# A change to a kernel

A Trainium2 kernel in raw Bass. Each change is traced through the code before it is run; then its result is given, and at the end why.

## The inputs

From the reference program:

~~~python
D_MODEL = 1024
BATCH = 1
SEQ = 512
DEPTH = 1
RET_HEADS = 4
RET_QK_DIM = 128
RET_V_DIM = 256
MLSTM_HEADS = 4
MLSTM_QK_DIM = 128
MLSTM_V_DIM = 256
CONV_WIDTH = 4
CHUNK = 128
ROPE_BASE = 10000.0
N_GROUPS = 4
EXPERTS_PER_GROUP = 8
N_EXPERTS = N_GROUPS * EXPERTS_PER_GROUP
TOP_K = 2
D_EXPERT = 512
MOE_BLOCK = 128
NORM_EPS = 1e-6
RET_QK = RET_HEADS * RET_QK_DIM
RET_V = RET_HEADS * RET_V_DIM
M_QK = MLSTM_HEADS * MLSTM_QK_DIM
M_V = MLSTM_HEADS * MLSTM_V_DIM
IN_SPLITS = (RET_QK, RET_QK, RET_V, RET_V, M_QK, M_QK, M_V, M_V, MLSTM_HEADS, MLSTM_HEADS, D_MODEL, D_MODEL)
D_IN = RET_QK * 2 + RET_V * 2 + M_QK * 2 + M_V * 2 + MLSTM_HEADS * 2 + D_MODEL * 2
kernel_name = "hybrid_retention_mlstm_hmoe"
_drawn_inputs = setup_inputs
def setup_inputs(seed: int = 0) -> dict:
    key = jax.random.key(seed)
    ks = jax.random.split(key, 24)
    L, D = DEPTH, D_MODEL
    def nrm(k, shape, scale):
        return jax.random.normal(k, shape, jnp.float32) * scale
    return {
        "x": nrm(ks[0], (BATCH, SEQ, D), 1.0),
        "norm_mix_w": 1.0 + nrm(ks[1], (L, D), 0.02),
        "w_in": nrm(ks[2], (L, D, D_IN), D ** -0.5),
        "ret_gn_w": 1.0 + nrm(ks[3], (L, RET_V), 0.02),
        "w_ret_branch": nrm(ks[4], (L, RET_V, D), RET_V ** -0.5),
        "mlstm_conv_w": nrm(ks[5], (L, CONV_WIDTH, 1, 2 * M_QK), CONV_WIDTH ** -0.5),
        "mlstm_conv_b": nrm(ks[6], (L, 2 * M_QK), 0.01),
        "b_igate": nrm(ks[7], (L, MLSTM_HEADS), 0.1),
        "b_fgate": jnp.linspace(3.0, 6.0, MLSTM_HEADS, dtype=jnp.float32)[None, :] + nrm(ks[8], (L, MLSTM_HEADS), 0.1),
        "mlstm_gn_w": 1.0 + nrm(ks[9], (L, M_V), 0.02),
        "w_mlstm_branch": nrm(ks[10], (L, M_V, D), M_V ** -0.5),
        "w_out": nrm(ks[11], (L, D, D), D ** -0.5),
        "norm_ffn_w": 1.0 + nrm(ks[12], (L, D), 0.02),
        "w_group": nrm(ks[13], (L, D, N_GROUPS), D ** -0.5),
        "b_group": nrm(ks[14], (L, N_GROUPS), 0.01),
        "w_expert_router": nrm(ks[15], (L, D, N_EXPERTS), D ** -0.5),
        "b_expert_router": nrm(ks[16], (L, N_EXPERTS), 0.01),
        "w_gate": nrm(ks[17], (L, N_EXPERTS, D, D_EXPERT), D ** -0.5),
        "w_up": nrm(ks[18], (L, N_EXPERTS, D, D_EXPERT), D ** -0.5),
        "w_down": nrm(ks[19], (L, N_EXPERTS, D_EXPERT, D), D_EXPERT ** -0.5),
        "norm_final_w": 1.0 + nrm(ks[20], (D,), 0.02),
    }
def setup_inputs(seed=0):
    import zlib
    import numpy as np
    out = dict(_drawn_inputs(seed))
    spreads = {}
    factors = {'ret_gn_w': 16.858,
     'mlstm_conv_b': 4.263,
     'b_igate': 64.0,
     'mlstm_gn_w': 10.724,
     'b_group': 16.979,
     'b_expert_router': 14.912,
     'norm_final_w': 8.726,
     'norm_ffn_w': 5.019}
    for name, (base, spread) in spreads.items():
        noise = np.random.default_rng([zlib.crc32(name.encode()), seed]).standard_normal(out[name].shape)
        drawn = base * np.exp(spread * noise) if base else spread * noise
        out[name] = jnp.asarray(drawn.astype(out[name].dtype))
    for name, factor in factors.items():
        out[name] = (out[name] * factor).astype(out[name].dtype)
    return out
~~~

## The kernel

This version passes the check below. Parts that the changes do not touch are left out, as marked.

~~~python
import concourse.bass as bass
from concourse import mybir
from contextlib import ExitStack
F32 = mybir.dt.float32
F32R = mybir.dt.float32r
F16 = mybir.dt.float16
I32 = mybir.dt.int32
ALU = mybir.AluOpType
ACT = mybir.ActivationFunctionType
AX = mybir.AxisListType
P = 128
T = 512
D = 1024
TT = T // P
# ... lines 15 to 19 left out
NE, NG, EG = 32, 4, 8
FE = 512
KF = FE // P
CAP = 64
# ... lines 24 to 31 left out
B_RQ, B_RK, B_MQ, B_MK, B_RV, B_MV, B_RG, B_GR, B_GM, B_MO, B_WR, B_WM, B_WO = 0, 1, 2, 3, 4, 6, 8, 10, 12, 14, 16, 18, 20
# ... lines 33 to 49 left out
ML_FIRST = ATTENTION[0]
DECAYS = (9, 10, 11, 12)
DECAY_EXPS = (10, 11, 12, 13)
QUERIES = (12, 13, 15, 20)
HALF = P // 2
LEAD = RING - 1
WAKE = 22
MIX_RAW = 3
MOE_RAW = 22
PAIRS = NE // 2
# ... lines 60 to 65 stand in the diff
K_IDENT = 16
K_RMASK = K_IDENT + P
K_NOTYET = K_RMASK + H * P
K_BEFORE = K_NOTYET + P
K_QDEC = K_BEFORE + P
K_COS = K_QDEC + H * P
K_SIN = K_COS + TT * 64
K_SLOT = K_SIN + TT * 64
K_PRIO = K_SLOT + CAP
K_SELH = K_PRIO + NE
# ... lines 76 to 79 left out
def hybrid_block(nc, x, norm_mix_w, w_in, ret_gn_w, w_ret, conv_w, conv_b, b_i, b_f, mlstm_gn_w, w_mlstm, w_out,
                 norm_ffn_w, w_group, b_group, w_router, b_router, w_gate, w_up, w_down, norm_final_w, consts, out):
    ctx = ExitStack()
    with ctx:
# ... lines 84 to 86 left out
        def sem(name):
            return ctx.enter_context(nc.semaphore(name))
# ... lines 89 to 105 left out
        convx = [at(f"convx{s}", k, [P, 4, 3 + T]) for s, k in enumerate((80, 128))]
# ... lines 107 to 110 left out
        rsg = [at(f"rsg{s}", k, [P, 512]) for s, k in enumerate((194 + K_QDEC * 4 / KB, 194 + K_COS * 4 / KB, 194 + K_RMASK * 4 / KB, 44.0625))]
# ... lines 112 to 122 left out
        raw_moe = [at(f"raw_moe{s}", k, [P, 4, 512]) for s, k in
                   enumerate([64, 72, 0, 8, 16, 24, 80, 88, 144.0625, 152.0625, 104, 120, TOP, TOP + 8, 32, 40, 48, 56, 96, 112, 194.5625, 186.0625])]
# ... lines 125 to 129 left out
        raw_mix = [at(f"raw_mix{s}", k, [P, 4, 512]) for s, k in enumerate((144.0625, 152.0625, 160.0625, 56))]
# ... lines 131 to 151 left out
        wrhot = at("wrhot", 184.0625, [P, 2, 2, TT * NE])
# ... lines 153 to 155 left out
        brt = at("brt", 189.3125, [P, 36])
        rt = at("rt", 189.5625, [P, 8, TT * NE])
# ... lines 158 to 176 left out
        stat = small("stat", [P, 4, 16])
# ... lines 178 to 182 left out
        over = Small.top - 2 * P * 4 / KB
        wk = small("wk", [P, 2, P])
        what = at("what", over, [P, 2, TT, NE], F16)
        lg = at("lg", over + 1, [P, TT, 36])
# ... lines 187 to 195 left out
        onesq = small("onesq", [P, P])
        ones16 = at("ones16", Small.top, [P, P], F16)
        before16 = at("before16", Small.top + 0.25, [P, P], F16)
        hot16 = at("hot16", Small.top + 0.5, [P, TT * NE], F16)
        prio = at("prio", Small.top + 0.75, [P, NE])
        rsq = small("rsq", [P, DV])
        assert Small.top <= TOP and base + (TOP + 16) * KB <= nc.sbuf_usable_end, (Small.top, base, nc.sbuf_usable_end)
        pj = ctx.enter_context(nc.psum_tensor("pj", [P, 4, 512], F32))
        cb = ctx.enter_context(nc.psum_tensor("cb", [P, 4, 512], F32))
        x_dram = nc.dram_tensor("x_scratch", [T, D], F32).ap()
# ... lines 206 to 212 stand in the diff
        pair_used = sem("pairs_used")
        full = [sem(f"bank_full{i}") for i in range(4)]
        free = [sem(f"bank_free{i}") for i in range(4)]
        v_own, a_own, p_own = sem("vector_own"), sem("scalar_own"), sem("pool_own")
        sq_ok, var_ok, root_ok = sem("squares"), sem("variance"), sem("root")
        vT, vC, zero_ok = sem("vectors_turned"), sem("vector_columns"), sem("memsets")
        xs_ok = sem("x_scaled")
        at_ok = sem("slots_ready")
        it_ok, wrt_ok = sem("slot_numbers_ready"), sem("router_weights_ready")
        hT_ps, hTh_ok, hTl_ok = sem("h_turned"), sem("h_heads"), sem("h_tails")
        gwh_ok, gwl_ok, g_ps, grow_a = sem("gate_w_then_h_sum_heads"), sem("gate_w_then_h_sum_tails"), sem("gates_in_psum"), sem("gate_rows_copied")
        f_abs, f_log, grow_ok, gtiny, gcol_ok = (sem(n) for n in (
            "forget_abs", "forget_log", "gate_rows_ready", "gate_columns_in_psum", "gate_columns_ready"))
        gex_in, gex_ok = sem("gate_exponents"), sem("gate_exps")
        gd_out, gb_in, gmix_ok, dt_in, dt_ok, wint_ok = (sem(n) for n in (
            "G_in_dram_then_third_weight_sums_in", "G_broadcast_in", "G_by_head", "decay_exponents", "decay_ready", "inter_weight_ready"))
        rope_ok, rqT_ps, rqT_ok, rkT_ps, rkT_ok = (sem(n) for n in (
            "rotated_then_h_sums", "rq_turned", "rqT_ready", "rk_turned", "rkT_ready"))
        r_s, r_st, r_o, r_out, r_R = (sem(n) for n in ("ret_scores", "ret_masked", "ret_products", "ret_out", "ret_state"))
        conv_a, conv_v, conv_s, mqk_ok, wq_ok = (sem(n) for n in (
            "conv_first_tap", "conv_taps", "conv_sigmoid", "mqk_ready", "weighted_q_ready"))
        m_s, m_st, m_wk, m_o, m_rc, m_C, m_h = (sem(n) for n in (
            "ml_scores", "ml_weighted", "ml_keys", "ml_products", "ml_denominator", "ml_state", "ml_out"))
        gs_ok, ret_ok, mo_v, hm_ok = sem("gate_sigmoids"), sem("ret_gated"), sem("ml_gated"), sem("ml_normed")
        sum_ok = sem("weight_sums_ready")
# ... lines 238 to 244 stand in the diff
        gat, ww_ok, wt_ps, wt_ok, tok_c, now_ok = (sem(n) for n in (
            "gathered", "weights_by_expert", "weights_in_psum", "weight_table_ready", "token_column", "pair_columns"))
        xT_ps, xT_ok, first_used = sem("pair_x_turned"), sem("pair_x_copied"), sem("first_chunks_used")
        g_f, u_f, y_f = sem("gate_full"), sem("up_full"), [sem("y_full_left"), sem("y_full_right")]
        sg_ok, h_ok, ht_ps, hf_ok = (sem(n) for n in ("gate_silu", "inner_ready", "inner_turned", "inner_copied"))
        yh_ok, yl_ok, oh_ok, c_ps, c_add = (sem(n) for n in ("y_heads", "y_tails", "token_hot", "combined", "combined_added"))
        fc_ps, fadd, fin_ok, out_in = (sem(n) for n in ("last_combined", "last_added", "out_ready", "out_stored"))
        past = sem("past_waits")
        block = ctx.enter_context(nc.Block())
        def chunk_of(m):
            n, k = divmod(m, PAIR_CHUNKS)
            return n, k // 4, k % 4 // 2, k % 2
# ... lines 257 to 260 left out
        def place(m):
            return m if m < GUEST else m - 1
        def chunk_at(q):
            return q if q < GUEST else q + 1
        def weights_of(m):
            return guest if m == GUEST else raw_moe[place(m) % MOE_RAW]
        def wait_chunk_used(eng, r, m):
            n, kind, half, a = chunk_of(m)
            if half == 0:
                eng.wait_ge(first_used, r * (6 * PAIRS) + 6 * n + 2 * kind + 2)
            else:
                eng.wait_ge((g_f, u_f, y_f[1])[kind], r * (2 * PAIRS) + 2 * n + 2)
# ... lines 273 to 345 left out
            return rsg[tile][:, :] if FAST[p] == B_RG else msg[:, tile, :]
        def bank_view(p, k):
            return pj[:, k, :].rearrange("p (c n) -> p c n", c=2) if FAST[p] in (B_GR, B_GM, B_MV) else pj[:, k, :]
        def ret_step(n):
            return n % 8 // 2, 2 * (n // 8) + n % 2
        def states_by(n):
            return 6 * (n // 8) + min(n % 8 + 1, 6)
        def mix_k(m):
            return m if m < KD else KD + (m - 4) % KD
        def wait_chunk(eng, r, m):
# ... lines 356 to 361 stand in the diff
        @block.sync
        def _(sp):
            def x_tile(t):
                sp.dma_start(xt[:, t, :], x[0][t * P:(t + 1) * P, :]).then_inc(x_in[t], 16)
            def mix_chunk(n):
                b, half = divmod(n, 2)
                if b < B_WR:
                    w, c0 = w_in[0], IN_COLS[b]
                else:
                    w, c0 = (w_ret, w_mlstm, w_out)[(b - B_WR) // 2][0], 512 * (b % 2)
# ... lines 372 to 375 left out
                elif m >= MIX_RAW:
                    sp.wait_ge(wl_ok, entry(B_WR, 0) + 2 * (m - MIX_RAW) + 2)
                elif m == 1:
# ... lines 379 to 381 left out
                sp.dma_start(raw_mix[slot_of(n)][:, :, :],
                             w[512 * half:512 * (half + 1), c0:c0 + 512].rearrange("(k p) n -> p k n", p=P))\
# ... lines 384 to 428 left out
            for n in range(2 * B_WR, 2 * BLOCKS):
                if n == 2 * B_WM + 2:
                    sp.wait_ge(tr_ps, 2 * KD)
                    sp.dma_start(x2[:, :, :], x[0].rearrange("(t p) d -> p t d", p=P)).then_inc(xr_in, 16)
                    for a in range(2):
                        rows = slice(512 * a, 512 * (a + 1))
                        sp.dma_start(wrt[:, 4 * a:4 * a + 4, 0:NG], w_group[0][rows, :].rearrange("(p k) n -> p k n", k=4)).then_inc(br_in, 16)
                        sp.dma_start(wrt[:, 4 * a:4 * a + 4, NG:36], w_router[0][rows, :].rearrange("(p k) n -> p k n", k=4)).then_inc(br_in, 16)
                        sp.dma_start(nwc[:, 4 * a:4 * a + 4], norm_ffn_w[0][rows].rearrange("(p k) -> p k", k=4)).then_inc(br_in, 16)
                    sp.dma_start(brt[:, 0:NG], b_group[0:1, :].to_broadcast([P, NG])).then_inc(br_in, 16)
                    sp.dma_start(brt[:, NG:36], b_router[0:1, :].to_broadcast([P, NE])).then_inc(br_in, 16)
                mix_chunk(n)
            def moe_chunk(m, r, used):
                n, kind, half, a = chunk_of(m)
                e, q = 2 * n + a, place(m)
                landed = c_in if m == GUEST else moe_in[q % MOE_RAW]
                if used:
                    if m == GUEST:
                        sp.wait_ge(c_add, r * (8 * PAIRS) + 2)
                    elif q >= MOE_RAW:
                        wait_chunk_used(sp, r, chunk_at(q - MOE_RAW))
                    else:
                        wait_chunk_used(sp, r - 1, chunk_at((R_CHUNKS - 2 - q) // MOE_RAW * MOE_RAW + q))
                    sp.sem_inc(past, 1)
                if kind == 2:
                    sp.dma_start(weights_of(m)[:, :, :].rearrange("p (f c) n -> p f (c n)", f=2),
                                 w_down[0][e].rearrange("(a p f) n -> p a f n", a=2, f=2)[:, half, :, :]).then_inc(landed, 16)
# ... lines 456 to 463 stand in the diff
            sp.wait_ge(it_ok, 1)
            moe_chunk(21, 0, False)
            sp.wait_ge(tr_ps, KD)
            moe_chunk(0, 0, False)
            moe_chunk(1, 0, False)
            sp.wait_ge(full[3], full_of(3, B_WO - 1))
            for m in (2, 3, 5, 6):
                moe_chunk(m, 0, False)
            sp.wait_ge(mgl_ok, KD)
            moe_chunk(7, 0, False)
# ... lines 474 to 497 left out
            for n, (t, cols) in enumerate(((0, slice(0, D)), (1, slice(0, D)), (2, slice(0, D)), (3, slice(0, 512)), (3, slice(512, D)))):
# ... lines 499 to 502 left out
        def _(pe):
            def turn(o, i, k=P):
                return nc.tensor.transpose(o, i, kc[0:k, K_IDENT:K_IDENT + k])
            def wake(n):
                for _ in range(n):
                    nc.tensor.matmul(pj[:, 3, 0:P], onesq[:, :], onesq[:, :], start=True, stop=True)
            pe.wait_ge(zero_ok, 1)
            wake(WAKE)
# ... lines 511 to 523 left out
            def mix_half(b, j, half, ah, al):
                s = entry(b, j) % RING
                if half == 0:
                    pe.wait_ge(wl_ok, entry(b, j) + 1)
                if b == 0:
                    pe.wait_ge(hTl_ok, KD * half + 2 * j + 2)
                for i in (2 * half, 2 * half + 1):
# ... lines 531 to 533 left out
                    for kk in range(2):
# ... lines 535 to 539 left out
                        for n, (lhsT, rhs) in enumerate(ops):
# ... lines 541 to 543 left out
                    elif i == 3:
                        m.then_inc(pair_used, 1)
            def ret_scores(i):
# ... lines 547 to 551 left out
                elif i >= 2:
# ... lines 553 to 566 left out
            def ml_scores(i):
# ... lines 568 to 573 left out
                elif i >= 2:
# ... lines 575 to 592 left out
            def turn_out(n):
# ... lines 594 to 596 left out
                elif n >= 4:
# ... lines 598 to 621 left out
            def block_of(b):
                act = (hTh, hTl) if b < B_WR else (retTh, retTl) if b < B_WM else (mixTh, mixTl) if b < B_WO else (mrgTh, mrgTl)
                if b == B_RK:
                    pe.wait_ge(gwl_ok, 2)
                    for k in range(KD):
                        for n, a_ in enumerate((hTh, hTl)):
# ... lines 628 to 672 left out
            def product_half(p, u, s):
# ... lines 674 to 677 left out
                elif u in (U_T1, U_22):
# ... lines 679 to 685 left out
                for v in range(2):
# ... lines 687 to 689 left out
                    for kk in range(2):
                        k = 2 * v + kk
                        for c in range(2 if columns else 1):
# ... lines 693 to 701 left out
                            for n, (lhsT, rhs) in enumerate(ops):
# ... lines 703 to 706 left out
                    elif s == 1:
# ... lines 708 to 730 left out
            def turn_stream(t):
                pe.wait_ge(free[t], free_of(t, BLOCKS - 1))
                for half in range(2):
                    bank = cb[:, 2 * t + half, :] if t < 2 else pj[:, 2 * t + half - TT, :]
                    for k in range(4):
                        m = turn(bank[:, k * P:(k + 1) * P], x2[:, t, 512 * half + k:512 * (half + 1):4])
                    m.then_inc(h2T_ps, 1)
            def logits(u):
# ... lines 739 to 741 left out
                for kk in range(KD // 2):
                    for a in range(2):
                        m = nc.tensor.matmul(cb[a * HALF:(a + 1) * HALF, u, cols], wrt[:, 2 * kk + a, :], h2T[:, 2 * kk + a, cols],
                                             start=kk == 0, stop=kk == KD // 2 - 1)
                        if kk == KD // 2 - 1:
                            m.then_inc(lgT_ps, 1)
            def logit_rows(u):
                pe.wait_ge(lgT_ok, u + 1)
# ... lines 750 to 760 left out
            def stay_awake(n):
                for _ in range(n):
                    nc.tensor.matmul(pj[:, 3, :], kc[:, K_IDENT:K_IDENT + P], x2[:, 0, 0:512], start=True, stop=True)
            stay_awake(6)
            pe.wait_ge(hot_in, 1)
            for t in range(TT + 1):
                for t2 in range(min(t + 1, TT)):
                    m = nc.tensor.matmul(cb[:, 1, t * NE:(t + 1) * NE], (before16 if t2 == t else ones16)[:, :], hot16[:, t2 * NE:(t2 + 1) * NE],
# ... lines 769 to 777 left out
            def gate_or_up(r, n, up, half, first=False):
                N, m = r * PAIRS + n, PAIR_CHUNKS * n + 4 * up + 2 * half
                if not up:
                    pe.wait_ge(xT_ok, N * 2 + (half + 1))
                if half == 0 and not first:
                    pe.wait_ge((sg_ok, h_ok)[up], N)
                wait_chunk(pe, r, m)
                wait_chunk(pe, r, m + 1)
                pe.sem_inc(past, 1)
                for k in range(4):
                    for a in range(2):
                        mm = nc.tensor.matmul(pj[a * CAP:(a + 1) * CAP, up, :], xT[:, 4 * half + k, a * CAP:(a + 1) * CAP],
# ... lines 790 to 795 stand in the diff
                    first = 256 * (f // 2) + f % 2
                    m = turn(cb[:, 1, f * P:(f + 1) * P], sg[:, first:first + 255:2])
                m.then_inc(ht_ps, 1)
            def down(r, n, half, first=False):
                N, m = r * PAIRS + n, PAIR_CHUNKS * n + 8 + 2 * half
                if half == 0:
                    pe.wait_ge(hf_ok, N + 1)
                    if not first:
                        pe.wait_ge(yl_ok, N * 2)
                wait_chunk(pe, r, m)
                wait_chunk(pe, r, m + 1)
                pe.sem_inc(past, 1)
                for n4 in range(4):
                    f, c = (n4 // 2, n4 % 2) if half == 0 else (n4 % 2, n4 // 2)
                    for a in range(2):
                        mm = nc.tensor.matmul(pj[a * CAP:(a + 1) * CAP, 2 + c, :], hf[:, 2 * half + f, a * CAP:(a + 1) * CAP],
                                              weights_of(m + a)[:, 2 * f + c, :], start=half == 0 and f == 0, stop=half == 1 and f == 1)
                        if f == 1 and half == 1:
                            mm.then_inc(y_f[c], 1)
                        elif f == 1 and c == 1:
                            mm.then_inc(first_used, 1)
# ... lines 817 to 829 left out
            def last_pair(r):
                n = PAIRS - 1
                N = r * PAIRS + n
# ... lines 833 to 843 left out
            def token_table(r):
                pe.wait_ge(hot_ok, r + 1)
                for n in range(2 * TT):
                    for a in range(2):
                        m = nc.tensor.matmul(cb[a * CAP:(a + 1) * CAP, 2, 0:PAIRS], at16[:, n // TT, n % TT, :], what[:, n // TT, n % TT, a:NE:2],
# ... lines 849 to 851 left out
            def slot_table(r):
# ... lines 853 to 855 left out
                for n in range(2 * TT):
                    k, t = divmod(n, TT)
                    for a in range(2):
                        m = nc.tensor.matmul(cb[a * CAP:(a + 1) * CAP, 3, 0:NE], at_slot[:, k, t, :], wrhot[:, k, :, t * NE + a:(t + 1) * NE:2],
# ... lines 860 to 862 left out
            def first_gate(r):
                turn_x(r * PAIRS, 0)
                turn_x(r * PAIRS, 1)
                for half in range(2):
                    gate_or_up(r, 0, 0, half, first=True)
            def all_pairs(r):
                N0 = r * PAIRS
                for half in range(2):
                    gate_or_up(r, 0, 1, half, first=True)
                turn_x(N0 + 1, 0)
                turn_h(N0)
                down(r, 0, 0, first=True)
                turn_x(N0 + 1, 1)
                down(r, 0, 1, first=True)
                def pair(n):
                    N = N0 + n
# ... lines 879 to 894 left out
            def last_sum(N):
# ... lines 896 to 898 left out
                pe.wait_ge(c_add, N * 8 + 2)
                pe.wait_ge(oh_ok, N + 1)
                stream(2)
                for g in range(8):
                    if g < 2:
                        pe.wait_ge(yl_ok, N * 2 + (g + 1))
                        pe.sem_inc(past, 1)
                    if g == 4:
                        stream(3)
                    t, c = divmod(g, 2)
# ... lines 909 to 917 stand in the diff
            with pe.If(most < CAP + 1):
                all_pairs(0)
                last_sum(PAIRS - 1)
            with pe.Else():
                with pe.Fori(1, ROUNDS, 1) as r:
                    with pe.If(most > r * CAP):
                        all_pairs(r - 1)
                        combine(r * PAIRS - 1, range(8))
                        token_table(r)
                        slot_table(r)
# ... lines 928 to 933 left out
        def _(act):
            chain = [0]
            def own(ins):
                chain[0] += 1
                ins.then_inc(a_own, 1)
                act.wait_ge(a_own, chain[0])
# ... lines 940 to 944 left out
            def root(n, width, c=0):
                act.wait_ge(var_ok, n + 1)
                nc.scalar.activation(stat[:, 1, c:c + width], stat[:, 0, c:c + width], ACT.Sqrt).then_inc(root_ok, 1)
# ... lines 948 to 955 left out
            def x_square(t):
                act.wait_ge(x_in[t], 16)
# ... lines 958 to 1196 left out
            for u in range(2):
                act.wait_ge(lgT_ps, 2 * u + 2)
                nc.scalar.activation(lgT[:, 256 * u:256 * (u + 1)], cb[:, u, 256 * u:256 * (u + 1)], ACT.Copy).then_inc(lgT_ok, 1)
            nc.scalar.activation(xg[:, :], onesq[:, 0:1].to_broadcast([P, D]), ACT.Copy, scale=0.0).then_inc(zero_ok, 1)
            act.wait_ge(e1_in, 1)
            nc.scalar.activation(rt[:, 5, 0:TT * NG], rt[:, 5, 0:TT * NG], ACT.Exp).then_inc(e1_ok, 1)
            act.wait_ge(e2_in, 1)
            nc.scalar.activation(rt[:, 6, 0:TT], rt[:, 6, 0:TT], ACT.Exp).then_inc(e2_ok, 1)
            def pair(N, last=False, first=False):
# ... lines 1206 to 1208 left out
                if last:
                    nc.scalar.activation(stat[:, 1, 0:TT], stat[:, 0, 0:TT], ACT.Sqrt)
                act.wait_ge(ht_ps, N + 1)
                nc.scalar.activation(hf[:, :, :].rearrange("p f n -> p (f n)"), cb[:, 1, :], ACT.Copy).then_inc(hf_ok, 1)
                if not first:
# ... lines 1214 to 1217 left out
            def all_pairs(r):
                N0 = r * PAIRS
                pair(N0, first=True)
# ... lines 1221 to 1228 left out
            nc.scalar.activation(stat[:, 1, 0:TT], onesq[:, 0:TT], ACT.Silu)
# ... lines 1230 to 1232 left out
            def final_square(t):
                act.wait_ge(*((fadd, 2 * t + 2) if t < 2 else (fc_ps, 2 * t + 2)))
                out_of_use = raw_moe[MOE_RAW - 1 - t // 2][:, 2 * (t % 2):2 * (t % 2) + 2, :]
# ... lines 1236 to 1245 left out
        def _(dve):
            chain = [0]
            def own(ins):
                chain[0] += 1
                ins.then_inc(v_own, 1)
                dve.wait_ge(v_own, chain[0])
            V = nc.vector
            def mix_tail(q):
                dve.wait_ge(wh_ok, q + 1)
                V.tensor_tensor(wl[:, q % RING, :, :], entry_source(q),
                                wh[:, q % RING, :, :].bitcast(F32), ALU.subtract).then_inc(wl_ok, 1)
            def variance(squares, width, dim, c=0):
                V.tensor_scalar(stat[:, 0, c:c + width], squares, 1.0 / dim, EPS, ALU.mult, ALU.add).then_inc(var_ok, 1)
            def inverse_root(n, width, c=0):
                v, s, y, z = (stat[:, a, c:c + width] for a in range(4))
# ... lines 1261 to 1265 left out
                own(V.scalar_tensor_tensor(y, z, 1.5, y, ALU.add, ALU.mult))
# ... lines 1267 to 1269 left out
            def x_scaled(u):
                dve.wait_ge(sq_ok, 2 * u + 2)
                rstd(u, ssq[:, 2 * u:2 * u + 2], 2, D, 2 * u)
                for t in (2 * u, 2 * u + 1):
                    V.tensor_scalar(xs0[:, t, :], xt[:, t, :], stat[:, 2, t:t + 1], None, ALU.mult).then_inc(xs_ok, 1)
            def h_tails(u, ks):
                for k in ks:
                    dve.wait_ge(hTh_ok, KD * u + k // 2 * 2 + 2)
                    part = slice(256 * u, 256 * (u + 1))
                    V.scalar_tensor_tensor(hTl[:, k, part], turned_bank(u, k), vcol[:, k:k + 1], hTh[:, k, part].bitcast(F32),
                                           ALU.mult, ALU.subtract).then_inc(hTl_ok, 1)
# ... lines 1281 to 1292 left out
            for a in range(2):
                dve.wait_ge(gwh_ok, a + 1)
                V.tensor_tensor(wgh[:, :, 64 + 32 * a:64 + 32 * a + H], wgr[:, :, H * a:H * a + H], wgh[:, :, 32 * a:32 * a + H].bitcast(F32), ALU.subtract).then_inc(gwl_ok, 1)
# ... lines 1296 to 1303 left out
            def ret_state(i):
# ... lines 1305 to 1310 left out
                else:
                    V.scalar_tensor_tensor(Rst[:, h, :], Rst[:, h, :], GAMMA[h] ** P, cb[:, 2 + i % 2, 0:DV], ALU.mult, ALU.add).then_inc(r_R, 1)
# ... lines 1313 to 1316 left out
            def ml_state(i):
# ... lines 1318 to 1327 left out
                elif c < TT - 1:
                    V.scalar_tensor_tensor(Cst[:, h, :], Cst[:, h, :], gex[:, 2, i:i + 1], cb[:, 2 + i % 2, P:P + DA], ALU.mult, ALU.add).then_inc(m_C, 1)
            def merged_tail(ct):
                dve.wait_ge(mgh_ok, ct + 1)
                V.tensor_tensor(mrgTl[:, ct, :], mrg[:, ct, :], mrgTh[:, ct, :].bitcast(F32), ALU.subtract).then_inc(mgl_ok, 1)
            def out_tail(n):
                dve.wait_ge(tr_h, n + 1)
                k = mix_k(n)
                V.scalar_tensor_tensor((retTl, mixTl)[k // KD][:, k % KD, :], cb[:, n % 4, :], vcol[:, 8 + k:9 + k],
                                       (retTh, mixTh)[k // KD][:, k % KD, :].bitcast(F32), ALU.mult, ALU.subtract).then_inc(tr_l, 1)
            def forget_sums():
                dve.wait_ge(f_log, 1)
                own(V.scalar_tensor_tensor(grow[:, 1, :], grow[:, 1, :], 0.0, grow[:, 2, :], ALU.min, ALU.subtract))
                for c in range(TT):
                    cs = slice(c * P, (c + 1) * P)
                    m = V.tensor_tensor_scan(grow[:, 2, cs], onesq[0:H, :], grow[:, 1, cs], 0.0, ALU.mult, ALU.add)
                own(m)
                own(V.tensor_tensor(grow[:, 3, :], grow[:, 0, :], grow[:, 2, :], ALU.subtract))
                own(V.memset(mprev[:, 0:1], 0.0))
            def running_max(c):
                cs, end = slice(c * P, (c + 1) * P), (c + 1) * P - 1
                own(V.tensor_tensor_scan(grow[:, 4, cs], grow[:, 3, cs], grow[:, 3, cs], mprev[:, c:c + 1], ALU.max, ALU.max))
                m = V.tensor_tensor(mprev[:, c + 1:c + 2], grow[:, 2, end:end + 1], grow[:, 4, end:end + 1], ALU.add)
# ... lines 1351 to 1354 left out
            def by_head():
                mask = selh[:, 0:H * P:P].unsqueeze(2).to_broadcast([H, H, TT])
                for a, v in enumerate((mprev[:, 0:TT], grow[:, 4, P - 1:T:P])):
                    m = V.tensor_tensor(gmix[:, a, :, :], v.unsqueeze(1).to_broadcast([H, H, TT]), mask, ALU.mult)
                m.then_inc(gmix_ok, 1)
            def gate_exponents():
# ... lines 1361 to 1364 left out
                V.scalar_tensor_tensor(gex[:, 0, :], gcol[:, 1, :], -1.0, gcol[:, 2, :], ALU.mult, ALU.subtract)
                V.tensor_tensor(gex[:, 1, :].rearrange("p (c h) -> p c h", h=H), gcol[:, 0, :].rearrange("p (c h) -> p c h", h=H), last, ALU.subtract)
                V.tensor_tensor(gex[:, 2, :].rearrange("p (c h) -> p c h", h=H), gcol[:, 3, :].rearrange("p (h c) -> p c h", h=H), last, ALU.subtract).then_inc(gex_in, 1)
            def part_tail(n):
# ... lines 1369 to 1372 left out
                V.tensor_tensor(dst[:, :, :], src[:, :, :], head[:, :, :].bitcast(F32), ALU.subtract).then_inc(gwl_ok, 1)
            def weight_sum(p, n, v):
# ... lines 1375 to 1386 left out
                V.tensor_tensor(t, t, quadrant_place(p, term)[:, ks, :], ALU.add).then_inc(sum_ok, 1)
# ... lines 1388 to 1399 left out
            def evict_block(p):
                for i in range(4):
# ... lines 1402 to 1413 left out
                    if p in (B_WO, B_WO + 1):
                        half = slice(512 * (p - B_WO), 512 * (p - B_WO + 1))
# ... lines 1416 to 1418 left out
                        V.tensor_tensor(x2[:, i, half], pj[:, i, :], x2[:, i, half], ALU.add).then_inc(free[i], 1)
                if p in (B_WM, B_WM + 1):
                    for i in range(4):
                        ct = 4 * (p - B_WM) + i
                        dve.wait_ge(free[i], free_of(i, p))
                        V.tensor_tensor(mrg[:, ct, :], mrg[:, ct, :], sgm[:, ct, :], ALU.add).then_inc(mg_ok, 1)
# ... lines 1425 to 1427 left out
            def ml_normed(half, n):
                dve.wait_ge(sq_ok, TT * (n + 2))
                rstd(3 + n, ssq[:, 8 * half:8 * half + 8], 8, DV)
                for t in range(TT):
                    for a in range(2):
                        hv = mva[:, t, 2 * half + a, 0:DV]
                        m = V.tensor_scalar(hv, hv, stat[:, 2, 4 * a + t:4 * a + t + 1], None, ALU.mult)
                m.then_inc(hm_ok, 1)
            def block_of(b):
                if b == B_WM + 1:
                    own(V.memset(ones16[:, :], 1.0))
                    own(V.tensor_copy(before16[:, :], kc[:, K_BEFORE:K_BEFORE + P]))
                    own(V.tensor_copy(prio[:, :], kc[:, K_PRIO:K_PRIO + NE]))
                    V.tensor_copy(iot[:, :], kc[:, K_SLOT:K_SLOT + CAP]).then_inc(it_ok, 1)
                if b == B_WO + 1:
                    dve.wait_ge(br_in, 128)
                    V.tensor_tensor(wrt[:, :, 0:36], wrt[:, :, 0:36], nwc[:, :].unsqueeze(2).to_broadcast([P, KD, 36]), ALU.mult)
                    V.memset(wrt[:, :, 36:HALF], 0.0)
                    V.tensor_tensor(fold[:, :], kc[:, K_IDENT:K_IDENT + HALF], kc[:, K_IDENT + HALF:K_IDENT + P], ALU.add).then_inc(wrt_ok, 1)
                if b == B_MQ:
                    dve.wait_ge(grow_a, 4)
                    own(V.scalar_tensor_tensor(grow[:, 1, :], grow[:, 1, :], bif[:, 1:2], grow[:, 3, :], ALU.add, ALU.add))
                    V.scalar_tensor_tensor(grow[:, 2, :], grow[:, 1, :], -1.0, grow[:, 1, :], ALU.mult, ALU.max).then_inc(f_abs, 1)
                    own(V.tensor_tensor(grow[:, 0, :], grow[:, 0, :], grow[:, 4, :], ALU.add))
                for j in range(4):
# ... lines 1453 to 1475 left out
                    if b in (B_MQ + 1, B_MK + 1):
# ... lines 1477 to 1479 left out
                        for tap in range(3):
                            m = V.scalar_tensor_tensor(dst, convx[n // 4][:, j, tap:tap + T], vcol[:, 32 + 8 * tap + n:33 + 8 * tap + n], dst, ALU.mult, ALU.add)
# ... lines 1482 to 1498 left out
            def decays(j):
                if j == 0:
                    dve.wait_ge(gb_in, 16)
                for c in range(TT):
                    m = V.scalar_tensor_tensor(dT[:, j, c * P:(c + 1) * P], gbc[:, j, c * P:(c + 1) * P], gcol[:, 0, 4 * c + j:4 * c + j + 1],
                                               kc[:, K_NOTYET:K_NOTYET + P], ALU.subtract, ALU.add)
# ... lines 1505 to 1510 left out
            def upper_left(p, s):
# ... lines 1512 to 1514 left out
                V.tensor_tensor(h, bank_view(p, 2 + s), h, ALU.add).then_inc(free[2 + s], 1)
            def upper_right(p, s):
                dve.wait_ge(free[s], F0 + 4 * p + 2)
                h = home(p, 0, 1, s)
                V.tensor_tensor(h, bank_view(p, 2 + s), h, ALU.subtract).then_inc(free[2 + s], 1)
            def lower_right(p, s):
# ... lines 1521 to 1523 left out
                V.tensor_tensor(h, h, bank_view(p, s), ALU.subtract).then_inc(free[s], 1)
# ... lines 1525 to 1531 left out
            def fast_half(p, u, s):
# ... lines 1533 to 1563 left out
                if x == 24:
                    inverse_root(2, 16)
                    V.tensor_copy(rret[:, :], stat[:, 2, :])
# ... lines 1567 to 1597 left out
                block_of(b)
            evict_block(BLOCKS - 1)
            for t in range(TT):
                dve.wait_ge(h2T_ps, 2 * t + 1)
                bank = cb[:, 2 * t, :] if t < 2 else pj[:, 2 * t - TT, :]
                V.tensor_copy(h2T[:, 0:4, t * P:(t + 1) * P], bank.rearrange("p (k n) -> p k n", k=4)).then_inc(h2T_v, 1)
            dve.wait_ge(sq_ok, 4 * TT)
            rstd(5, ssq[:, 0:TT], TT, D)
            dve.wait_ge(lg_ps, 2)
            def tiles(a, n):
# ... lines 1608 to 1624 stand in the diff
                                tiles(3, NG).unsqueeze(3).to_broadcast([P, TT, NG, EG]), ALU.add))
            m1, m2 = rt[:, 7, 8:8 + TT], rt[:, 7, 16:16 + TT]
            own(V.reduce_max(m1, el, AX.X))
# ... lines 1628 to 1636 stand in the diff
            ppos = cb[:, 1, 0:TT * NE].rearrange("p (t e) -> p t e", e=NE)
            for k in range(2):
                m = V.tensor_tensor(tiles(3 + k, NE), ppos, tiles(1 + k, NE), ALU.mult)
            own(m)
            for k in range(2):
                m = V.reduce_sum(pos[:, k, :], tiles(3 + k, NE), AX.X)
            own(m)
            def weights():
                dve.wait_ge(e1_ok, 1)
                gw, ee, dd = rt[:, 7, 24:24 + TT], rt[:, 6, 0:TT], rt[:, 7, 32:32 + TT]
                for k in range(2):
                    V.tensor_tensor(wrhot[:, k, 1, :].rearrange("p (t n) -> p t n", n=NE), tiles(1 + k, NE),
                                    stat[:, 2, 0:TT].unsqueeze(2).to_broadcast([P, TT, NE]), ALU.mult)
                own(V.reduce_sum(gw, tiles(5, NG), AX.X))
                dve.wait_ge(e2_ok, 1)
                own(V.tensor_scalar(dd, ee, 1.0, None, ALU.add))
# ... lines 1653 to 1655 left out
                for k in range(2):
                    m = V.tensor_tensor(wrhot[:, k, 0, :].rearrange("p (t n) -> p t n", n=NE), tiles(1 + k, NE),
                                        slotw[:, k, :].unsqueeze(2).to_broadcast([P, TT, NE]), ALU.mult)
                m.then_inc(ww_ok, 1)
            dve.sem_inc(c_add, 2)
            def add(N, groups):
                for g in groups:
# ... lines 1663 to 1665 left out
                    V.tensor_tensor(part, part, cb[:, 2 + g % 2, :], ALU.add).then_inc(c_add, 1)
            def x_copy(N, part):
                dve.wait_ge(xT_ps, N * 2 + (part + 1))
                ks = slice(4 * part, 4 * part + 4)
                V.tensor_tensor(xT[:, ks, :], cb[:, part, :].rearrange("p (k n) -> p k n", k=4), nwc[:, ks].unsqueeze(2).to_broadcast([P, 4, P]),
                                ALU.mult).then_inc(xT_ok, 1)
            def pair(N, last=False, bare=False):
                if last:
                    add(N - 1, range(0, 2))
                dve.wait_ge(now_ok, N + 1)
                if not bare:
                    add(N - 1, range(2, 6) if last else range(0, 2))
# ... lines 1678 to 1682 left out
                if not bare and not last:
                    add(N - 1, range(2, 4))
                if not last:
                    x_copy(N + 1, 1)
                if not bare:
                    add(N - 1, range(6, 8) if last else range(4, 8))
                V.tensor_scalar(hot[:, :], irow[:, :], now[:, 0:1], None, ALU.is_equal).then_inc(oh_ok, 1)
                for c in range(2):
                    dve.wait_ge(yh_ok, N * 2 + (c + 1))
                    V.scalar_tensor_tensor(yl[:, c * 512:(c + 1) * 512], pj[:, 2 + c, :], now[:, 1:2], yh[:, c * 512:(c + 1) * 512].bitcast(F32),
                                           ALU.mult, ALU.subtract).then_inc(yl_ok, 1)
            def tables(r):
                N0 = r * PAIRS
                if not isinstance(r, int):
                    dve.wait_ge(it_ok, r)
                    V.tensor_scalar(iot[:, :], iot[:, :], float(CAP), None, ALU.add).then_inc(it_ok, 1)
# ... lines 1699 to 1701 left out
                where = pos[:, :, :].rearrange("p k t -> p (k t)").unsqueeze(2).to_broadcast([P, 2 * TT, CAP])
                slots = iot[:, :].unsqueeze(1).to_broadcast([P, 2 * TT, CAP])
                V.tensor_tensor(at16[:, :, :, :].rearrange("p k t s -> p (k t) s"), where, slots, ALU.is_equal).then_inc(hot_ok, 1)
                if isinstance(r, int):
                    own(V.reduce_max(rt[:, 7, 40:41], cb[:, 1, TT * NE:(TT + 1) * NE], AX.X))
                    V.tensor_copy(cnt[:, 0:1], rt[0:1, 7, 40:41]).then_inc(cnt_ok, 1)
                dve.wait_ge(tab_ps, r * 2 + 2)
                V.tensor_scalar(tok_tab[:, :], cb[:, 2, 0:PAIRS], float(NO_TOKEN), None, ALU.add).then_inc(tab_ok, 1)
                if isinstance(r, int):
                    own(V.tensor_scalar(rt[0:1, 7, 48:48 + ROUNDS - 1], kc[0:1, K_LIMIT:K_LIMIT + ROUNDS - 1], rt[0:1, 7, 40:41], None, ALU.is_lt))
                    own(V.reduce_sum(rt[0:1, 7, 41:42], rt[0:1, 7, 48:48 + ROUNDS - 1], AX.X))
                    V.tensor_copy(cnt[:, 1:2], rt[0:1, 7, 41:42]).then_inc(cnt_ok, 1)
                V.tensor_tensor(at_slot[:, :, :, :].rearrange("p k t s -> p (k t) s"), where, slots, ALU.is_equal).then_inc(at_ok, 1)
                if isinstance(r, int):
                    weights()
                V.tensor_scalar(slot_tab[:, :, 0], cb[:, 2, 0:PAIRS], float(NO_TOKEN), None, ALU.add)
                x_copy(N0, 0)
                x_copy(N0, 1)
            def all_pairs(r):
                N0 = r * PAIRS
                dve.wait_ge(wt_ps, r * 2 + 2)
                V.tensor_copy(slot_tab[:, :, 1:3].rearrange("p n c -> p c n"), cb[:, 3, 0:NE].rearrange("p (c n) -> p c n", c=2)).then_inc(wt_ok, 1)
# ... lines 1724 to 1730 left out
            with dve.Fori(1, ROUNDS, 1) as r:
                with dve.If(most > r * CAP):
                    all_pairs(r - 1)
                    add(r * PAIRS - 1, range(8))
# ... lines 1735 to 1737 left out
            for g in range(4):
# ... lines 1739 to 1741 left out
                V.tensor_tensor(part, part, final_banks(t)[:, c, :], ALU.add).then_inc(fadd, 1)
            def scaled(t, src, cols):
                V.scalar_tensor_tensor(x2[:, t, cols], src, stat[:, 2, t:t + 1], wfin[:, cols], ALU.mult, ALU.mult).then_inc(fin_ok, 1)
# ... lines 1745 to 1760 left out
        def _(pool):
# ... lines 1762 to 1767 left out
            def own(ins):
                chain[0] += 1
                ins.then_inc(p_own, 1)
                pool.wait_ge(p_own, chain[0])
            def rotate(t, src, done):
# ... lines 1773 to 1775 left out
                cos = kc[:, K_COS + 64 * t:K_COS + 64 * (t + 1)].unsqueeze(1)
                sin = kc[:, K_SIN + 64 * t:K_SIN + 64 * (t + 1)].unsqueeze(1).to_broadcast([P, H, 64])
                a_ = rtmp[:, 0, :].rearrange("p (h a d) -> p h a d", h=H, a=2)
                b_ = rtmp[:, 1, :].rearrange("p (h a d) -> p h a d", h=H, a=2)
                nc.gpsimd.tensor_tensor(rtmp[:, 0, :].rearrange("p (g d) -> p g d", d=64), src[:, t, :].rearrange("p (g d) -> p g d", d=64),
                                cos.to_broadcast([P, 2 * H, 64]), ALU.mult)
                nc.gpsimd.tensor_tensor(b_[:, :, 0, :], xx[:, :, 1, :], sin, ALU.mult)
                own(nc.gpsimd.tensor_tensor(b_[:, :, 1, :], xx[:, :, 0, :], sin, ALU.mult))
                nc.gpsimd.tensor_tensor(xx[:, :, 0, :], a_[:, :, 0, :], b_[:, :, 0, :], ALU.subtract)
                last = nc.gpsimd.tensor_tensor(xx[:, :, 1, :], a_[:, :, 1, :], b_[:, :, 1, :], ALU.add)
# ... lines 1786 to 1790 left out
            for t in range(TT):
# ... lines 1792 to 1794 left out
                nc.gpsimd.tensor_tensor(kk, kk, kc[:, K_KDEC:K_KDEC + H].unsqueeze(2).to_broadcast([P, H, DK]), ALU.mult).then_inc(rope_ok, 1)
# ... lines 1796 to 1798 left out
            pool.dma_start(gbc[:, :, :], g_dram.to_broadcast([P, H, T])).then_inc(gb_in, 16)
# ... lines 1800 to 1802 left out
            def combined(dst, first, terms):
                for n, (term, op) in enumerate(terms):
                    for k in range(4):
                        m = G.tensor_tensor(dst[:, k, :], (dst if n else first)[:, k, :], term[:, k, :].bitcast(F32), op)
# ... lines 1807 to 1812 left out
            combined(first21f, hTh[:, low, upper].bitcast(F32),
                     ((hTh[:, high, upper], ALU.subtract), (hTl[:, low, upper], ALU.add), (hTl[:, high, upper], ALU.subtract)))
            pool.wait_ge(rope_ok, 2 * TT + 1)
            combined(secondf, first21f, ((hTh[:, low, lower], ALU.subtract), (hTl[:, low, lower], ALU.subtract)))
            pool.wait_ge(rope_ok, 2 * TT + 2)
            combined(fourthf, secondf, ((hTh[:, high, lower], ALU.add), (hTl[:, high, lower], ALU.add)))
            combined(thirdf, hTh[:, low, lower].bitcast(F32),
                     ((hTh[:, low, upper], ALU.subtract), (hTl[:, low, lower], ALU.add), (hTl[:, low, upper], ALU.subtract)))
            for p in range(len(FAST)):
# ... lines 1822 to 1824 left out
                for v in range(2):
                    pool.wait_ge(gd_out, 16 + 16 * (2 * p + v))
                    pool.dma_start(raw_mix[role(p, U_T3)][:, 2 * v:2 * v + 2, :],
                                   w_in[0][512 + 256 * v:768 + 256 * v, c0:c0 + 512].rearrange("(k p) n -> p k n", p=P),
                                   accum_op=ALU.add).then_inc(gd_out, 16)
            pool.wait_ge(st_in, 16 * TT)
            pool.wait_ge(zero_ok, 4)
            def gather(N, n, copies=0, first=False):
                if not first:
                    pool.wait_ge(xT_ps, N * 2)
                pool.sem_inc(past, 1)
                if isinstance(n, int):
# ... lines 1837 to 1844 left out
            def columns(N, n, first=False):
                if not first:
                    pool.wait_ge(yl_ok, N * 2)
                pool.sem_inc(past, 1)
                col = slice(n, n + 1) if isinstance(n, int) else bass.ds(n, 1)
                pool.tensor_copy(now[:, :].unsqueeze(1), slot_tab[:, col, :]).then_inc(now_ok, 1)
            def first_gather(r):
                pool.wait_ge(tab_ok, r + 1)
                gather(r * PAIRS, 0, first=True)
            def all_pairs(r):
# ... lines 1855 to 1857 left out
                columns(N0, 0, first=True)
# ... lines 1859 to 1874 left out
            pool.dma_start(wfin[:, :], norm_final_w.rearrange("(a d) -> a d", a=1).to_broadcast([P, D])).then_inc(wf_in, 16)
def constants():
# ... lines 1877 to 1896 left out
    k[:, K_PRIO:K_PRIO + NE] = NE - np.arange(NE)
# ... lines 1898 to 1900 left out
_INS = ['x', 'norm_mix_w', 'w_in', 'ret_gn_w', 'w_ret_branch', 'mlstm_conv_w', 'mlstm_conv_b', 'b_igate', 'b_fgate',
        'mlstm_gn_w', 'w_mlstm_branch', 'w_out', 'norm_ffn_w', 'w_group', 'b_group', 'w_expert_router',
        'b_expert_router', 'w_gate', 'w_up', 'w_down', 'norm_final_w']
def kernel(**inputs):
# ... lines 1905 to 1910 left out
    for name in _INS:
        a = _np.ascontiguousarray(inputs[name])
        arrays[f"in_{name}_dram"] = a
        args.append(nc.dram_tensor(f"in_{name}_dram", a.shape, _mybir.dt.from_np(a.dtype), kind="ExternalInput").ap())
    arrays["in_consts_dram"] = constants()
    args.append(nc.dram_tensor("in_consts_dram", arrays["in_consts_dram"].shape, F32, kind="ExternalInput").ap())
    args.append(nc.dram_tensor("out_0_dram", (1, T, D), F32, kind="ExternalOutput").ap())
# ... lines 1918 to 1920 left out
~~~

## The check

Each version is built for the chip and then run in the instruction-level simulator with its race detector on. The run must end, and the outputs must be finite and agree with the reference within bounds. A version can fail by a data race, a semaphore race, a deadlock, NaN or inf, wrong values, a read of memory that it has not written, or a refusal by the build. The simulator fills memory that was never written with NaN and refuses most reads of bytes that still belong to an earlier tile.

## Change 1, to the kernel above

~~~diff
--- before.py
+++ after.py
@@ -60,6 +60,7 @@
 PAIR_CHUNKS = 12
 R_CHUNKS = PAIR_CHUNKS * PAIRS
 GUEST = 4
+HALVED = (MOE_RAW + 1, MOE_RAW + 2)
 K_KDEC = 0
 K_TOK = K_KDEC + H
 K_LIMIT = K_TOK + TT
@@ -206,7 +207,7 @@
         g_dram = nc.dram_tensor("g_scratch", [1, H, T], F32).ap()
         c_in, v_in, wg_in, br_in, xr_in, wf_in, st_in = (sem(n) for n in (
             "consts_then_guest_in", "vectors_in", "gate_w_then_fourth_place_in", "router_weights_then_token_row_in", "identity_then_x_again_in", "final_row_in", "stream_in_dram"))
-        x_in = [sem(f"x_in{t}") for t in range(TT)]
+        x_in = [sem(f"x_in{t}" + "_then_first_halves_in" * (t == 0)) for t in range(TT)]
         raw_in = [sem(f"raw_in{s}") for s in range(MIX_RAW)] + [wg_in]
         moe_in = [sem(f"moe_in{s}") for s in range(MOE_RAW)]
         wh_ok, wl_ok = sem("heads_ready"), sem("tails_ready")
@@ -238,7 +239,7 @@
         tr_ps, tr_h, tr_l = sem("out_turned"), sem("out_heads"), sem("out_tails")
         mg_ok, mgh_ok, mgl_ok = sem("merged"), sem("merged_heads"), sem("merged_tails")
         h2T_ps, h2T_v, h2T_a = (sem(n) for n in ("stream_turned", "turned_by_vector", "turned_by_scalar"))
-        lgT_ps, lgT_ok = sem("logit_columns"), sem("logit_columns_copied")
+        lgT_ps, lgT_ok = sem("logit_columns_then_first_halves_used"), sem("logit_columns_copied")
         lg_ps, e1_in, e1_ok, e2_in, e2_ok, hot_in, pos_ps, hot_ok, tab_ps, tab_ok, cnt_ok = (sem(n) for n in (
             "logits", "group_exponents", "group_exps", "expert_exponents", "expert_exps", "routed", "positions",
             "one_hot_ready", "table_in_psum", "table_ready", "largest_count_then_rounds_ready"))
@@ -356,6 +357,8 @@
             if m == GUEST:
                 eng.wait_ge(c_in, r * 16 + 64)
                 return
+            if m in HALVED:
+                eng.wait_ge(x_in[0], 48)
             s = place(m) % MOE_RAW
             loads = (R_CHUNKS - 2 - s) // MOE_RAW + 1
             eng.wait_ge(moe_in[s], r * (16 * loads) + 16 * (place(m) // MOE_RAW + 1))
@@ -456,8 +459,24 @@
                 else:
                     sp.dma_start(weights_of(m)[:, :, :],
                                  (w_gate, w_up)[kind][0][e].rearrange("(a p k) n -> p a k n", a=2, k=4)[:, half, :, :]).then_inc(landed, 16)
+            def halved_chunks():
+                def half_of(m, f):
+                    n, kind, half, a = chunk_of(m)
+                    e, w = 2 * n + a, weights_of(m)[:, 2 * f:2 * f + 2, :]
+                    if kind == 2:
+                        return sp.dma_start(w.rearrange("p c n -> p (c n)"),
+                                            w_down[0][e].rearrange("(a p f) n -> p a f n", a=2, f=2)[:, half, f, :])
+                    return sp.dma_start(w, (w_gate, w_up)[kind][0][e].rearrange("(a p k) n -> p a k n", a=2, k=4)[:, half, 2 * f:2 * f + 2, :])
+                for a, m in enumerate(HALVED):
+                    sp.wait_ge(lgT_ps, a + 5)
+                    half_of(m, 0).then_inc(x_in[0], 16)
+                sp.wait_ge(first_used, 2)
+                for m in HALVED:
+                    half_of(m, 1).then_inc(moe_in[place(m) % MOE_RAW], 16)
             def round_chunks(r):
-                for m in range(MOE_RAW + 1 if isinstance(r, int) else 0, R_CHUNKS):
+                if isinstance(r, int):
+                    halved_chunks()
+                for m in range(HALVED[1] + 1 if isinstance(r, int) else 0, R_CHUNKS):
                     moe_chunk(m, r, True)
             moe_chunk(13, 0, False)
             moe_chunk(14, 0, False)
@@ -790,6 +809,8 @@
                                               weights_of(m + a)[:, k, :], start=half == 0 and k == 0, stop=half == 1 and k == 3)
                         if k == 3:
                             mm.then_inc((g_f, u_f)[up] if half else first_used, 1)
+                        elif k == 1 and first and not up and half == 0 and isinstance(r, int):
+                            mm.then_inc(lgT_ps, 1)
             def turn_h(N):
                 pe.wait_ge(h_ok, N + 1)
                 for f in range(KF):
@@ -909,9 +930,9 @@
                     product(final_banks(t)[:, c, :], g, t < 2).then_inc(fc_ps, 1)
             stay_awake(1)
             token_table(0)
-            stay_awake(3)
+            stay_awake(2)
             slot_table(0)
-            stay_awake(2)
+            wake(2)
             first_gate(0)
             pe.wait_ge(cnt_ok, 1)
             most = pe.value_load(cnt[0:1, 0:1], min_val=0, max_val=T)
@@ -1608,17 +1629,17 @@
                 return rt[:, a, 0:TT * n].rearrange("p (t n) -> p t n", n=n)
             def first_best(score, best, n, a_, b_):
                 x_, y_ = tiles(a_, n), rt[:, b_, 0:TT]
-                own(V.tensor_tensor(x_, score, best.unsqueeze(2).to_broadcast([P, TT, n]), ALU.is_equal))
-                own(V.tensor_tensor(x_, x_, prio[:, NE - n:NE].unsqueeze(1).to_broadcast([P, TT, n]), ALU.mult))
+                for t in range(TT):
+                    m = V.scalar_tensor_tensor(x_[:, t, :], score[:, t, :], best[:, t:t + 1], prio[:, NE - n:NE], ALU.is_equal, ALU.mult)
+                own(m)
                 own(V.reduce_max(y_, x_, AX.X))
                 own(V.tensor_tensor(x_, x_, y_.unsqueeze(2).to_broadcast([P, TT, n]), ALU.is_equal))
-            own(V.tensor_tensor(lg[:, :, :], cb[:, 2, 0:TT * 36].rearrange("p (t n) -> p t n", n=36),
-                                stat[:, 2, 0:TT].unsqueeze(2).to_broadcast([P, TT, 36]), ALU.mult))
-            own(V.tensor_tensor(lg[:, :, :], lg[:, :, :], brt[:, :].unsqueeze(1).to_broadcast([P, TT, 36]), ALU.add))
+            for t in range(TT):
+                m = V.scalar_tensor_tensor(lg[:, t, :], cb[:, 2, t * 36:(t + 1) * 36], stat[:, 2, t:t + 1], brt[:, :], ALU.mult, ALU.add)
+            own(m)
             gl, el = lg[:, :, 0:NG], lg[:, :, NG:36]
             gmax = rt[:, 7, 0:TT]
             own(V.reduce_max(gmax, gl, AX.X))
-            V.tensor_tensor(tiles(5, NG), gl, gmax.unsqueeze(2).to_broadcast([P, TT, NG]), ALU.subtract).then_inc(e1_in, 1)
             first_best(gl, gmax, NG, 3, 4)
             own(V.tensor_scalar(tiles(3, NG), tiles(3, NG), -1.0, BIG, ALU.add, ALU.mult))
             own(V.tensor_tensor(el.rearrange("p t (g e) -> p t g e", g=NG), el.rearrange("p t (g e) -> p t g e", g=NG),
@@ -1628,9 +1649,10 @@
             first_best(el, m1, NE, 1, 4)
             own(V.scalar_tensor_tensor(el, tiles(1, NE), -2 * BIG, el, ALU.mult, ALU.add))
             own(V.reduce_max(m2, el, AX.X))
-            V.tensor_tensor(rt[:, 6, 0:TT], m2, m1, ALU.subtract).then_inc(e2_in, 1)
             first_best(el, m2, NE, 2, 4)
             V.tensor_tensor(hot16[:, :], rt[:, 1, :], rt[:, 2, :], ALU.add).then_inc(hot_in, 1)
+            V.tensor_tensor(tiles(5, NG), gl, gmax.unsqueeze(2).to_broadcast([P, TT, NG]), ALU.subtract).then_inc(e1_in, 1)
+            V.tensor_tensor(rt[:, 6, 0:TT], m2, m1, ALU.subtract).then_inc(e2_in, 1)
             for k in range(2):
                 V.tensor_tensor(what[:, k, :, :], tiles(1 + k, NE), kc[:, K_TOK:K_TOK + TT].unsqueeze(2).to_broadcast([P, TT, NE]), ALU.mult)
             dve.wait_ge(pos_ps, 1)
~~~

### Trace

1. The hunks in order.
   - `HALVED = (23, 24)`.
   - `x_in[0]` and `lgT_ps` get longer names and second uses.
   - `wait_chunk` adds `x_in[0] >= 48` for chunks 23 and 24.
   - `halved_chunks` loads those two chunks into slots 0 and 1 in two halves, and `round_chunks` then starts at 25 for an integer round.
   - `gate_or_up` adds a `lgT_ps` increment at `k == 1`.
   - One `stay_awake(3)` becomes 2, and one `stay_awake(2)` becomes `wake(2)`, into PSUM `pj` bank 3.
   - On the Vector engine, `first_best` and the `lg` computation become per-tile `scalar_tensor_tensor`. The `e1_in` and `e2_in` producers move after `hot_in`.

2. Chunk arithmetic. `place(23)` is 22 and `place(24)` is 23, so modulo 22 the slots are 0 and 1. `chunk_of(23)` is (1, 2, 1, 1): pair 1, down, half 1, expert 3. `chunk_of(24)` is (2, 0, 0, 0): gate, expert 4. The previous owners are chunks 0 and 1, the gate chunks of pair 0, half 0, a = 0 and 1. The old path waited for `first_used >= 2` for both, and the new second halves keep exactly that wait.

3. Shapes. For chunk 23, `w.rearrange("p c n -> p (c n)")` on rows 2f:2f+2 is [128, 1024], and the source `[:, half, f, :]` of `"(a p f) n -> p a f n"` is [128, 1024]. The old load put `f` in rows 2f and 2f+1 as well, and `down` reads `[:, 2 * f + c, :]`. For chunk 24 both sides are [128, 2, 512] with k = 2f, 2f+1. Both agree.

4. Can a first half land on rows still being read? The new line `elif k == 1 and first and not up and half == 0 and isinstance(r, int)` fires twice: at a = 0, then at a = 1. `logits(u)` increments `lgT_ps` twice per u, and the Scalar waits `2 * u + 2` for u = 0, 1 make the earlier total 4. So value 5 means matmul (k = 1, a = 0) is done, and value 6 means (k = 1, a = 1).
   SP waits `a + 5`: 5 before writing slot 0 rows 0:2, and 6 before slot 1 rows 0:2. Slot 0 rows 0 and 1 are read by (k = 0, a = 0) and (k = 1, a = 0). The Trainium skill's TensorE page states that matmuls start and complete in program order, so value 5 covers both. Rows 2 and 3 are still being read, but those bytes are disjoint. Rows 2:4 are written after `first_used >= 2`, which comes from both k = 3 matmuls. Closed.

5. How often does the new increment fire? `first_gate(0)` passes r = 0, up = 0, half 0 and 1, and only half 0 qualifies. The calls in `all_pairs` that pass `first=True` have up = 1. Later rounds carry a loop register, which fails `isinstance`. The total is therefore 6. The Scalar waits for 2 and 4 are met by earlier TensorE increments. No increment of another engine is mixed in.

6. Is waiting on a sum of two DMAs unsafe? `x_tile(0)` gives 16, and the Scalar `x_square` waits 16. The two first halves then give 32 and 48. The DMA page warns that two DMAs in flight sharing a semaphore make an intermediate value ambiguous. The new wait is 48, the full total, so it can pass only with every increment in.
   Could an early wait of 16 be met by a new increment? The new DMAs follow `lgT_ps >= 5`, which depends on the whole normalised input and so on tile 0 having arrived. Lines that might touch `x_in[0]` again are partly left out; the printed ones show one 16. Closed on those.

7. Second halves and `moe_in`. Slots 0 and 1 each get 16 from chunk 0 or 1, then 16 from the second half. `wait_chunk` for place 22 or 23 asks for `16 * (22 // 22 + 1)` = 32. Chunk 23 is waited for in `down` of pair 1, half 1, and chunk 24 in the gate of pair 2; each also waits for 48. The round totals stay the same, since each halved chunk still adds 16 to its slot's semaphore. In a later round `x_in[0] >= 48` already holds and the normal chunk load raises `moe_in` alone, so the data wait is intact.

8. Next reuse of the slots. Place 44 waits for chunk 23: `y_f[1] >= 4`. Place 45 waits for chunk 24: `first_used >= 14`. Per pair `first_used` still gets 2 + 2 + 2, because the `elif` leaves the `k == 3` branch alone. The consumers waited for both halves, so no older half can still be in flight.

9. Deadlock on SP? It blocks on `lgT_ps` 5, then 6, then `first_used` 2, all raised by `gate_or_up(0, 0, 0, 0)`. That call needs chunks 0 and 1, loaded near `sp.wait_ge(tr_ps, KD)`, and `xT_ok`. The old code blocked at the same place on a later event of that same call. No cycle is added.

10. Waking matmuls. `wake` reads `onesq` and writes `pj[:, 3, 0:P]` with start and stop. Is `onesq` still alive? It is a `small` buffer. The aliases `ones16`, `before16`, `hot16` and `prio` start at `Small.top` taken after it, and `what` and `lg` are placed from a top taken before `wk`, spanning 1 KiB up to the middle of `wk`, so they end before `onesq`. The Scalar engine also still reads it late, in `onesq[:, 0:1]` and the `Silu` warm-up. The bank region is a subset of what `stay_awake` wrote, and `down` later opens bank 3 with `start=half == 0 and f == 0`. No new reader appears. Closed.

11. `lg`: `scalar_tensor_tensor(lg[:, t, :], cb[:, 2, t*36:(t+1)*36], stat[:, 2, t:t+1], brt[:, :], mult, add)`. It has one PSUM tensor, one SBUF tensor and an fp32 [P, 1] scalar, all starting at partition 0, so it is legal by the PSUM page's limit of one PSUM tensor input. `lg_ps >= 2` precedes it, `brt` was awaited through `br_in` 128, and `stat` row 2 was read at this point before too. The product then sum is the same arithmetic. The four writes are disjoint and `own(m)` follows the last. VectorE is strict FIFO, and the reader `reduce_max` follows that wait.

12. `first_best`: (score == best) * prio per tile, shapes [128, n] with n = 4 or 32. `best[:, t:t + 1]` is a column of `gmax`, `m1` or `m2`, each owned before the call. `prio[:, NE - n:NE]` matches n, and it was filled in `block_of(B_WM + 1)`. The result equals the old two instructions, and `own(m)` comes before `reduce_max`.

13. Moved subtractions: are the operands still the old values? `tiles(5, NG)` needs `gl` and `gmax`. The group penalty and the `-2 * BIG` update write `el`, columns 4 to 35, never columns 0 to 3. `gmax` is `rt[:, 7, 0:4]`; `m1` is at 8 and `m2` at 16, so nothing overwrites it. `first_best` writes rows 1 to 4 of `rt`, not 5 or 6. `what` is 512 bytes at `over`, and `lg` is at `over + 1` KiB, so they are separate.

14. Does the delayed `e1_in` block something? The Scalar raises the `zero_ok` that Pool needs before waiting for `e1_in`. The Vector engine next waits `pos_ps`, which needs `hot_in`, already raised. `e1_ok` and `e2_ok` are awaited in `weights()`, after both increments. The order e1, then e2 matches the Scalar program. No cycle.

15. Weighing. The riskiest new access is the DMA into slots 0 and 1 rows 0:2 while the gate matmuls still read those slots. It is closed by `sp.wait_ge(lgT_ps, a + 5)` against the k = 1 increments, and its reader by `eng.wait_ge(x_in[0], 48)`. What remains is an unprinted use of `x_in[0]` or `lgT_ps`. The forecast is a pass.

Verdict before the run: it passes the check (chance of passing: 89 in 100).

### Result

The version passed the check. It also gave the right result on a Trainium2 chip.

## Why change 1 passed

A near version failed with a data race:

~~~text
RaceCondition: Single-core race (core 0)
WRITE(raw_moe0_86) without proper synchronization with prior op WRITE(raw_moe0_86) that updates moe_in0 to 16, but this WRITE only waited on moe_in0 >= 0. Both are SDMA packets (numbered per (queue, engine) ring, over the whole run, in the order their producers registered them): prior is packets on HWDGE queue of SP (qSPDynamicHW) engines 0,1,2,3,4,5,6,7,8,9,10,11,12,13,14,15 (#66 on engine 0); current is packets on HWDGE queue of SP (qSPDynamicHW) engines 0,1,2,3,4,5,6,7,8,9,10,11,12,13,14,15 (#91 on engine 0): same ring (engine 0), but no packet from #66 up to (not including) #91 carries DMB [cut]
[cut]
~~~

From that version to this one:

~~~diff
--- before.py
+++ after.py
@@ -469,5 +469,5 @@
                     return sp.dma_start(w, (w_gate, w_up)[kind][0][e].rearrange("(a p k) n -> p a k n", a=2, k=4)[:, half, 2 * f:2 * f + 2, :])
                 for a, m in enumerate(HALVED):
-                    sp.wait_ge(lgT_ps, a + 3)
+                    sp.wait_ge(lgT_ps, a + 5)
                     half_of(m, 0).then_inc(x_in[0], 16)
                 sp.wait_ge(first_used, 2)
~~~

The riskiest point is the early DMA into `raw_moe` slots 0 and 1, which still hold chunks 0 and 1. `sp.wait_ge(lgT_ps, a + 5)` keeps it right. The printed `logits(u)` adds 2 per call, and the Scalar waits `2 * u + 2` reach 4. So 5 and 6 can come only from the new increments at `k == 1` in `gate_or_up`.

Those matmuls follow `wait_chunk(pe, r, m)` and `wait_chunk(pe, r, m + 1)`. Value 5 therefore means that chunk 0 has landed in slot 0 and that its rows 0 and 1 have been read by the a = 0 matmuls. The TensorE page gives the rule that matmuls complete in order. Rows 2 and 3 wait for `first_used` 2.

The near version waited for `a + 3`, that is 3 and 4, which the logits alone supply. Nothing then stood between the new write and chunk 0's own load. The message says so: the prior write to `raw_moe0` updates `moe_in0` to 16, while the later one "only waited on moe_in0 >= 0". Being on the same ring gave no order; the DMA page says that an SDMA queue does not order the writes of two DMAs and that the completion semaphore does.

The trace in hindsight. The forecast was right. Step 4 decided it by counting the old total of `lgT_ps` as 4. It argued only from the reads of the slot; the near version's message is about the earlier load's write, which the same wait covers through `wait_chunk`.

One detail of step 10 is off: `lg` holds 4 × 36 fp32 values, 576 bytes, so it ends a little past the middle of the 1 KiB `wk`, still before `onesq`. Steps 4, 5 and 6 rested partly on left-out lines: the calls of `logits`, the rest of `all_pairs`, and other uses of `x_in[0]`. Step 10 rested on the unprinted `Small` allocator. The passing run shows no race from any of these in the simulator, and the chip run gave the right result.

To carry over. When an old semaphore is reused to release a buffer early, add up its earlier increments and check that the new threshold lies above that total. Check too that the releasing event follows a wait on the previous DMA's completion as well as the reads.
